# A change to a kernel

A Trainium2 kernel in Tile. Each change is traced through the code before it is run; then its result is given, and at the end why.

## The inputs

From the reference program:

~~~python
D_MODEL = 1024
BATCH = 1
SEQ = 256
DEPTH = 2
HEAD_DIM = 64
N_DIFF_HEADS = 4
DIFF_V_DIM = 2 * HEAD_DIM
DIFF_QK = N_DIFF_HEADS * 2 * HEAD_DIM
DIFF_WIDTH = N_DIFF_HEADS * DIFF_V_DIM
N_FOX_HEADS = 8
FOX_WIDTH = N_FOX_HEADS * HEAD_DIM
N_BUCKETS = 32
MAX_DISTANCE = 128
Q_BLOCK = 128
N_KEYS = 128
N_EXPERTS = N_KEYS * N_KEYS
PEER_HEADS = 8
PEER_TOPK = 16
PEER_QDIM = 256
PEER_HALF = PEER_QDIM // 2
TOKEN_BLOCK = 128
EPS = 1e-6
IN_SIZES = (DIFF_QK, DIFF_QK, DIFF_WIDTH, FOX_WIDTH, FOX_WIDTH, FOX_WIDTH, N_FOX_HEADS, D_MODEL, D_MODEL)
IN_WIDTH = sum(IN_SIZES)
CTX_LEN = 256
GRID_W = 64
N_MOD = 9
D_FF = 2816
FNET_GROUPS = 4
FNET_GROUP_DIM = 128
FNET_DIM = FNET_GROUPS * FNET_GROUP_DIM
NA_HEADS = 8
NA_HEAD_DIM = 64
NA_DIM = NA_HEADS * NA_HEAD_DIM
NA_KH = 8
NA_KW = 16
AB_IN_DIM = FNET_DIM + 3 * NA_DIM
AB_OUT_DIM = FNET_DIM + NA_DIM
MLA_HEADS = 8
MLA_NOPE = 128
MLA_ROPE = 64
MLA_V = 128
MLA_Q_RANK = 384
MLA_KV_RANK = 128
ROPE_BASE = 10000.0
def setup_inputs(seed=0):
    out = dict(first_inputs(seed))
    for name, value in second_inputs(seed + 1).items():
        if name != "x":
            out[name + "_2"] = value
    return out
def setup_inputs(seed=0):
    import zlib
    import numpy as np
    out = dict(_drawn_inputs(seed))
    spreads = {}
    factors = {'b_forget': 2.676,
     'diff_subln_g': 4.432,
     'norm2_g': 6.366,
     'final_norm_g': 2.815,
     'norm_g_2': 8.0,
     'ab_rpb_2': 8.0,
     'mla_g_q_2': 8.0,
     'mla_g_kv_2': 26.296,
     'final_g_2': 7.883}
    for name, (base, spread) in spreads.items():
        noise = np.random.default_rng([zlib.crc32(name.encode()), seed]).standard_normal(out[name].shape)
        drawn = base * np.exp(spread * noise) if base else spread * noise
        out[name] = __import__('jax').numpy.asarray(drawn.astype(out[name].dtype))
    for name, factor in factors.items():
        out[name] = (out[name] * factor).astype(out[name].dtype)
    return out
~~~

## The kernel

This version passes the check below. Parts that the changes do not touch are left out, as marked.

~~~python
import math
from contextlib import ExitStack
import concourse.bass as bass
import concourse.tile as tile
from concourse import mybir
F32 = mybir.dt.float32
F32R = mybir.dt.float32r
U32 = mybir.dt.uint32
AF = mybir.ActivationFunctionType
ALU = mybir.AluOpType
AX = mybir.AxisListType
NEG = -1.0e30
EPS = 1e-6
DEPTH = 2
DFF_CH = 22
ADA = dict(gate=5, norm2=0, na=9, ffn=3, mixe=3)
AHEAD, NAT, NAT0 = 17, 15, 10
SMB, SBB, PSM = 4, 4, (2, 1, 1)
MIXSPLIT = lambda nc, i: None
class Emit:
    def __init__(self, tc, ctx, a):
        self.tc, self.nc, self.ctx, self.a = tc, tc.nc, ctx, a
        nc = self.nc
        self.const = ctx.enter_context(tc.tile_pool(name="const", bufs=1))
        self.ring = ctx.enter_context(tc.tile_pool(name="ring", bufs=1))
        self.ps = ctx.enter_context(tc.tile_pool(name="psum", bufs=4, space=bass.MemoryType.PSUM))
        self.small = ctx.enter_context(tc.tile_pool(name="small", bufs=4))
    def sec(self, n):
        pass
    def phase_psum(self, es, name, **bufs):
        self.pp = es.enter_context(self.tc.tile_pool(name="ps_" + name, bufs=1, space=bass.MemoryType.PSUM,
                                                     reuse_waits="tile"))
        self.pbufs = bufs
    def psum(self, shape, tag):
        return self.pp.tile(shape, F32, tag=tag, name=tag, bufs=self.pbufs[tag])
    def psg(self, shape):
        return self.ps.tile(shape, F32, tag="A", name="A")
    def load(self, src, n):
        raw = self.ring.tile([128, 2048], F32, tag="raw", name="raw", bufs=3)
        self.nc.sync.dma_start(raw[:, :n], src)
        return raw
    def split(self, raw, n, eng=None):
        nc = self.nc
        hi = self.ring.tile([128, 2048], F32R, tag="hi", name="hi", bufs=2)
        lo = self.ring.tile([128, 2048], F32R, tag="lo", name="lo", bufs=2)
        for o in range(0, n, 1024):
            c = slice(o, min(n, o + 1024))
            nc.scalar.activation(hi[:, c], raw[:, c], AF.Copy)
            e = eng[o // 1024] if isinstance(eng, tuple) else eng or nc.vector
            e.tensor_tensor(lo[:, c], raw[:, c], hi[:, c].bitcast(F32), op=ALU.subtract)
        return hi, lo
    def weights(self, src, n, eng=None):
        return self.split(self.load(src, n), n, eng)
    def mm3(self, out, l, r, first, last):
        nc = self.nc
        nc.tensor.matmul(out, l[0], r[0], start=first, stop=False)
        nc.tensor.matmul(out, l[0], r[1], start=False, stop=False)
        nc.tensor.matmul(out, l[1], r[0], start=False, stop=last)
    def hilo(self, hi, lo, src):
        self.nc.scalar.activation(hi, src, AF.Copy)
        self.nc.vector.tensor_tensor(lo, src, hi.bitcast(F32), op=ALU.subtract)
    def rstd(self, ss, n, d):
        nc = self.nc
        m = self.small.tile([128, n], F32, tag="rm%d" % n, name="rm")
        nc.vector.tensor_scalar(m, ss, 1.0 / d, EPS, op0=ALU.mult, op1=ALU.add)
        r = self.small.tile([128, n], F32, tag="rr%d" % n, name="rr")
        nc.gpsimd.tensor_tensor(r, m, self.mhalf[:, :n], op=ALU.pow)
        return r
    def gbcast(self, pool, src, n, tag):
        t = pool.tile([128, n], F32, tag=tag, name=tag)
        self.nc.gpsimd.dma_start(t, src.partition_broadcast(128))
        return t
    def constants(self):
        nc, a, c = self.nc, self.a, self.const
        kp = c.tile([128, 364], F32, name="kpack")
# ... lines 76 to 83 left out
        self.iota = c.tile([128, 128], F32, name="iota")
        nc.gpsimd.iota(self.iota, pattern=[[1, 128]], base=0, channel_multiplier=0,
                       allow_small_or_imprecise_dtypes=True)
        self.ones = c.tile([128, 128], F32, name="ones")
        nc.vector.memset(self.ones, 1.0)
        self.mhalf = c.tile([128, 8], F32, name="mhalf")
        nc.vector.memset(self.mhalf, -0.5)
        self.mods = [c.tile([128, 72, 2], F32, name="mods%d" % l) for l in range(DEPTH)]
    def norm_tok(self, pool, X, g, hT, raw=None):
        nc = self.nc
        xg, dg = {}, []
        for tb in range(2):
            ss = []
            for b in range(2):
                c = slice(512 * b, 512 * b + 512)
                junk = pool.tile([128, 512], F32, tag="nsqj", name="nsqj", bufs=2)
                s_ = self.small.tile([128, 1], F32, tag="ss%d" % b, name="ss")
                nc.scalar.activation(junk, X[:, tb, c], AF.Square, accum_out=s_)
                ss.append(s_)
                xg[tb, b] = pool.tile([128, 512], F32, tag="njunk", name="xg", bufs=4)
                nc.vector.tensor_tensor(xg[tb, b], X[:, tb, c], g[:, c], op=ALU.mult)
            m0 = self.small.tile([128, 1], F32, tag="nm0", name="nm0")
            nc.vector.tensor_scalar(m0, ss[0], 1.0 / 1024, EPS, op0=ALU.mult, op1=ALU.add)
            m = self.small.tile([128, 1], F32, tag="nm1", name="nm1")
            nc.vector.tensor_scalar(m, ss[1], 1.0 / 1024, m0, op0=ALU.mult, op1=ALU.add)
            r = self.small.tile([128, 1], F32, tag="nr1", name="nr1")
            nc.gpsimd.tensor_tensor(r, m, self.mhalf[:, :1], op=ALU.pow)
            d = pool.tile([128, 128], F32, tag="ndiag", name="ndiag", bufs=2)
            nc.vector.tensor_scalar(d, self.ident, r, None, op0=ALU.mult)
            dg.append(d)
        for b in range(2):
            for tb in range(2):
                p = self.psg([128, 4, 128])
                for q in range(4):
                    nc.tensor.matmul(p[:, q, :], xg[tb, b][:, 128 * q:128 * q + 128], dg[tb], start=True, stop=True)
                sl = (slice(None), slice(4 * b, 4 * b + 4), slice(128 * tb, 128 * tb + 128))
                if hT is not None:
                    self.hilo(hT[0][sl], hT[1][sl], p)
                if raw is not None:
                    nc.vector.tensor_copy(raw[sl], p)
    def ada_setup(self):
        nc, a, c = self.nc, self.a, self.const
        self.ada_todo = [(l, nb) for l in range(DEPTH) for nb in range(18)]
        self.sc = c.tile([128, 8, 32], F32, name="adasc")
        nc.vector.memset(self.sc, 0.0)
        nc.scalar.activation(self.sc[:, :, 0:2], self.cv, AF.Silu)
    def ada(self, n):
        for _ in range(min(n, len(self.ada_todo))):
            self.ada_block(*self.ada_todo.pop(0))
    def ada_block(self, l, nb):
        nc, a = self.nc, self.a
        p = self.psg([128, 512])
        for kh in range(2):
            w = self.load(a["ada_w"][l, nb, kh], 2048)
            for cidx in range(4):
                nc.tensor.matmul(p[32 * cidx:32 * cidx + 32, :], self.sc[:, 4 * kh + cidx, :],
                                 w[:, 512 * cidx:512 * cidx + 512], start=kh == 0, stop=kh == 1,
                                 tile_position=(0, 32 * cidx))
        e = self.small.tile([128, 512], F32, tag="adae", name="adae", bufs=2)
        nc.scalar.activation(e, p, AF.Copy)
        p2 = self.psg([128, 4, 2])
        for q in range(4):
            nc.tensor.matmul(p2[:, q, :], e[:, 128 * q:128 * q + 128], self.adasel, start=True, stop=True)
        nc.vector.tensor_tensor(self.mods[l][:, 4 * nb:4 * nb + 4, :], p2,
                                self.adab[:, l, 4 * nb:4 * nb + 4].unsqueeze(2).to_broadcast([128, 4, 2]),
                                op=ALU.add)
    def softmax_rows(self, pool, ps, mask, nk, tag):
        nc = self.nc
        sb = pool.tile([128, 256], F32, tag=tag, name="sb", bufs=SBB)
        mx = pool.tile([128, 1], F32, tag="mx", name="mx", bufs=SMB)
        nc.vector.tensor_tensor_reduce(sb[:, :nk], ps, mask, 1.0, -3.0e38, ALU.add, ALU.max, mx)
        nm = pool.tile([128, 1], F32, tag="nm", name="nm", bufs=SMB)
        nc.vector.tensor_scalar(nm, mx, -1.0, None, op0=ALU.mult)
        s = pool.tile([128, 1], F32, tag="sm", name="sm", bufs=SMB)
        nc.scalar.activation(sb[:, :nk], sb[:, :nk], AF.Exp, bias=nm, accum_out=s)
        r = pool.tile([128, 1], F32, tag="sr", name="sr", bufs=SMB)
        nc.vector.reciprocal(r, s)
        return sb, r
    def mixer1(self, l, X):
        nc, a, tc = self.nc, self.a, self.tc
        lam_init = 0.8 - 0.6 * math.exp(-0.3 * l)
        with ExitStack() as es:
            P = es.enter_context(tc.tile_pool(name="mix%d" % l, bufs=1, reuse_waits="tile"))
            self.phase_psum(es, "mix%d" % l, S=PSM[0], T=PSM[1], Y=PSM[2])
            row = P.tile([128, 1424], F32, name="row")
            (nc.sync if l == 0 else nc.gpsimd).dma_start(row, a["mixrow"][l].partition_broadcast(128))
            g1, lam, subg, bfb = row[:, 0:1024], row[:, 1024:1280], row[:, 1280:1408], row[:, 1408:1424]
            pack = P.tile([128, 2560], F32, name="pack")
            nc.gpsimd.dma_start(pack, a["mixpack"][l])
            biasd = pack[:, 0:1536].rearrange("p (h k) -> p h k", h=4)
            maskf = pack[:, 1536:1920]
            tri = pack[:, 1920:2432].rearrange("p (b k) -> p b k", b=2)
            wffr = pack[:, 2432:2560].rearrange("p (k n) -> p k n", k=8)
            hT = (P.tile([128, 8, 256], F32R, name="hTh"), P.tile([128, 8, 256], F32R, name="hTl"))
            self.sec("m1norm")
            self.norm_tok(P, X, g1, hT)
            lp = P.tile([128, 2, 64], F32, name="lp")
            lv = lam.rearrange("p (a b d) -> p a b d", a=2, b=2)
            nc.vector.tensor_tensor(lp, lv[:, :, 0, :], lv[:, :, 1, :], op=ALU.mult)
            ls2 = P.tile([128, 2], F32, name="ls2")
            nc.vector.tensor_reduce(ls2, lp, axis=AX.X, op=ALU.add)
            nc.scalar.activation(ls2, ls2, AF.Exp)
            nlam = P.tile([128, 1], F32, name="nlam")
# ... lines 187 to 189 left out
            def fm_pair(i):
                w = self.weights(a["w_in_fm"][l, i], 2048, MIXSPLIT(nc, i))
                p = self.psg([128, 2, 256])
                for c in range(2):
                    for k in range(8):
                        o = (c * 8 + k) * 128
                        self.mm3(p[:, c, :], (w[0][:, o:o + 128], w[1][:, o:o + 128]),
                                 (hT[0][:, k, :], hT[1][:, k, :]), k == 0, k == 7)
                return p
            def tm_block(i):
                ps = [self.psg([128, 512]) for _ in range(2)]
                for kh in range(2):
                    w = self.weights(a["w_in_tm"][l, 2 * i + kh], 2048, MIXSPLIT(nc, 4 * i))
                    for tb in range(2):
                        for k4 in range(4):
                            k = 4 * kh + k4
                            ts = slice(128 * tb, 128 * tb + 128)
                            ws = slice(512 * k4, 512 * k4 + 512)
                            self.mm3(ps[tb], (hT[0][:, k, ts], hT[1][:, k, ts]), (w[0][:, ws], w[1][:, ws]),
                                     k == 0, k == 7)
                return ps
            qk = {}
            for nm in ("d", "f"):
                qT = P.tile([128, 4, 256], F32, name="qT" + nm)
                kP = P.tile([128, 4, 2, 256], F32, name="kP" + nm)
                nc.gpsimd.memset(kP[64:128, :, 0, :], 0.0)
                nc.gpsimd.memset(kP[0:64, :, 1, :], 0.0)
                qk[nm] = (qT, kP)
            vtok = {nm: P.tile([128, 2, 512], F32, name="v" + nm) for nm in ("d", "f")}
            self.sec("m1misc")
            def project(gi, nm):
# ... lines 221 to 225 left out
                for i in range(2):
                    p = fm_pair(4 * gi + 2 + i)
                    nc.vector.tensor_copy(kP[0:64, 2 * i:2 * i + 2, 0, :], p[0:64])
                    nc.vector.tensor_copy(kP[64:128, 2 * i:2 * i + 2, 1, :], p[64:128])
                ps = tm_block(gi)
                for tb in range(2):
                    nc.scalar.activation(vtok[nm][:, tb, :], ps[tb], AF.Copy)
            project(0, "d")
            wffh = P.tile([128, 8, 16], F32R, name="wffh")
            wffl = P.tile([128, 8, 16], F32R, name="wffl")
            self.hilo(wffh, wffl, wffr)
            pf = self.psum([128, 2, 16], "Y")
            for tb in range(2):
                for k in range(8):
                    ts = slice(128 * tb, 128 * tb + 128)
                    self.mm3(pf[:, tb, :], (hT[0][:, k, ts], hT[1][:, k, ts]),
                             (wffh[:, k, :], wffl[:, k, :]), k == 0, k == 7)
            sh = [128, 2, 16]
            z = P.tile(sh, F32, name="fz")
            nc.vector.tensor_tensor(z, pf, bfb.unsqueeze(1).to_broadcast(sh), op=ALU.add)
            az = P.tile(sh, F32, name="faz")
            nc.vector.scalar_tensor_tensor(az, z, -1.0, z, op0=ALU.mult, op1=ALU.max)
            ez = P.tile(sh, F32, name="fez")
            nc.scalar.activation(ez, az, AF.Exp, scale=-1.0)
            u1 = P.tile(sh, F32, name="fu1")
            nc.vector.tensor_scalar(u1, ez, 1.0, None, op0=ALU.add)
            d1 = P.tile(sh, F32, name="fd1")
            nc.vector.tensor_scalar(d1, u1, -1.0, None, op0=ALU.add)
            nc.vector.tensor_tensor(d1, ez, d1, op=ALU.subtract)
            ru = P.tile(sh, F32, name="fru")
            nc.vector.reciprocal(ru, u1)
            nc.vector.tensor_tensor(d1, d1, ru, op=ALU.mult)
            lu = P.tile(sh, F32, name="flu")
            nc.scalar.activation(lu, u1, AF.Ln)
            nc.vector.tensor_tensor(lu, lu, d1, op=ALU.add)
            lsg = P.tile([128, 2, 128], F32, name="flsg")
            nc.gpsimd.memset(lsg, 0.0)
            nc.vector.scalar_tensor_tensor(lsg[:, :, 0:16], z, 0.0, lu, op0=ALU.min, op1=ALU.subtract)
            pc = self.psum([128, 256], "Y")
            for tb in range(2):
                nc.tensor.matmul(pc, lsg[:, tb, :], tri[:, tb, :], start=tb == 0, stop=tb == 1)
            cT = P.tile([128, 256], F32, name="fcT")
            nc.scalar.activation(cT, pc, AF.Copy)
            yf = (P.tile([128, 4, 256], F32R, name="yfh"), P.tile([128, 4, 256], F32R, name="yfl"))
            yd = (P.tile([128, 4, 256], F32R, name="ydh"), P.tile([128, 4, 256], F32R, name="ydl"))
            self.sec("diff")
            qT, kP = qk["d"]
            for tb in range(2):
                nk = 128 * (tb + 1)
                ts = slice(128 * tb, 128 * tb + 128)
                po = self.psum([128, 4, 128], "Y")
                for h in range(4):
                    mk = biasd[:, h, 128 * tb:128 * tb + nk] if tb else biasd[:, h, 0:128]
                    p = self.psum([128, 2, 256], "S")
                    e = []
                    for m in range(2):
# ... lines 282 to 284 left out
                    nr = P.tile([128, 1], F32, tag="nr", name="nr", bufs=SMB)
# ... lines 286 to 288 left out
                    nc.vector.scalar_tensor_tensor(w[:, :nk], w[:, :nk], e[0][1], e[1][0][:, :nk],
                                                   op0=ALU.mult, op1=ALU.add)
                    pt = self.psum([128, 2, 128], "T")
                    for kb in range(tb + 1):
                        nc.tensor.transpose(pt[:, kb, :], w[:, 128 * kb:128 * kb + 128], self.ident)
                    wT = P.tile([128, 2, 128], F32, tag="wT", name="wT", bufs=4)
# ... lines 295 to 298 left out
                o = P.tile([128, 4, 128], F32, tag="njunk", name="do", bufs=4)
                nc.scalar.activation(o, po, AF.Copy)
                sq = P.tile([128, 4, 128], F32, tag="njunk", name="dsq", bufs=4)
                nc.vector.tensor_tensor(sq, o, o, op=ALU.mult)
                ss = self.small.tile([128, 4], F32, tag="ss4", name="ss4")
# ... lines 304 to 306 left out
                nc.vector.tensor_tensor(o, o, subg.unsqueeze(1).to_broadcast([128, 4, 128]), op=ALU.mult)
                pt = self.psum([128, 4, 128], "T")
                for h in range(4):
                    nc.tensor.transpose(pt[:, h, :], o[:, h, :], self.ident)
# ... lines 311 to 314 left out
            for tb in range(2):
                nk = 128 * (tb + 1)
                ts = slice(128 * tb, 128 * tb + 128)
                mk = maskf[:, 128 * tb:128 * tb + nk] if tb else maskf[:, 0:128]
                py = self.psum([128, 4, 128], "Y")
                for h in range(8):
                    p = self.psum([128, 256], "S")
                    dl = P.tile([128, 128], F32, tag="fdl", name="fdl", bufs=3)
                    nc.vector.tensor_scalar(dl, cT[:, ts], self.fsel[:, 0:1], self.fsel[:, 2 + h:3 + h],
                                            op0=ALU.mult, op1=ALU.add)
                    dr = P.tile([128, 256], F32, tag="fdr", name="fdr", bufs=3)
# ... lines 326 to 330 left out
                    nc.vector.tensor_scalar(sb[:, :nk], sb[:, :nk], r, None, op0=ALU.mult)
                    pt = self.psum([128, 2, 128], "T")
                    for kb in range(tb + 1):
                        nc.tensor.transpose(pt[:, kb, :], sb[:, 128 * kb:128 * kb + 128], self.ident)
                    wT = P.tile([128, 2, 128], F32, tag="wT", name="wT", bufs=4)
# ... lines 336 to 342 left out
            gab = P.tile([128, 16, 256], F32, name="gab")
            for i in range(8):
                p = fm_pair(8 + i)
                nc.vector.tensor_copy(gab[:, 2 * i:2 * i + 2, :], p)
                if i >= 8 - ADA["gate"]:
                    self.ada(1)
            for i in range(4):
                nc.scalar.activation(gab[:, 4 * i:4 * i + 4, :], gab[:, 4 * i:4 * i + 4, :], AF.Sigmoid)
            self.sec("do")
            mg = (P.tile([128, 8, 256], F32R, name="hTh"), P.tile([128, 8, 256], F32R, name="hTl"))
            td = P.tile([128, 8, 256], F32, name="kPd")
            for j, (nm, y) in enumerate((("w_do", yd), ("w_fo", yf))):
                for half in range(2):
                    w = self.weights(a[nm][l, half], 2048)
                    for q in range(0, 4, 2):
                        m = 4 * half + q
                        p = self.psg([128, 2, 256])
                        for z in range(2):
                            for k in range(4):
# ... lines 362 to 366 left out
                        else:
                            t = P.tile([128, 2, 256], F32, tag="mt", name="mt", bufs=2)
# ... lines 369 to 372 left out
            for dh in range(2):
                ps = [self.psg([128, 512]) for _ in range(2)]
                for kh in range(2):
                    w = self.weights(a["w_out"][l, 2 * dh + kh], 2048)
                    for tb in range(2):
                        ts = slice(128 * tb, 128 * tb + 128)
                        for k4 in range(4):
                            k = 4 * kh + k4
                            ws = slice(512 * k4, 512 * k4 + 512)
                            self.mm3(ps[tb], (mg[0][:, k, ts], mg[1][:, k, ts]), (w[0][:, ws], w[1][:, ws]),
                                     k == 0, k == 7)
                for tb in range(2):
                    xs = X[:, tb, 512 * dh:512 * dh + 512]
                    nc.vector.tensor_tensor(xs, ps[tb], xs, op=ALU.add)
    def peer(self, l, X, native_pairs, ahead):
        nc, a, tc = self.nc, self.a, self.tc
        with ExitStack() as es:
            P = es.enter_context(tc.tile_pool(name="peer%d" % l, bufs=1, reuse_waits="tile"))
            self.phase_psum(es, "peer%d" % l, S=1, T=1, U=2)
            hT = (P.tile([128, 8, 256], F32R, name="phTh"), P.tile([128, 8, 256], F32R, name="phTl"))
            idxT = P.tile([128, 3, 256], F32, name="idxT")
            def u_pair(pi):
                raw = self.load(a["expert_u"][l, pi], 2048)
                p = self.psum([128, 2, 256], "U")
                nat = pi < native_pairs
                if not nat:
                    w = self.split(raw, 2048)
                for c in range(2):
                    for k in range(8):
                        o = (c * 8 + k) * 128
                        if nat:
                            nc.tensor.matmul(p[:, c, :], raw[:, o:o + 128], hF[:, k, :], start=k == 0, stop=k == 7)
                        else:
                            self.mm3(p[:, c, :], (w[0][:, o:o + 128], w[1][:, o:o + 128]),
                                     (hT[0][:, k, :], hT[1][:, k, :]), k == 0, k == 7)
                act = P.tile([128, 2, 256], F32, tag="act", name="act", bufs=ahead)
                nc.scalar.activation(act, p, AF.Gelu)
                return act
            acts = {}
            hF = P.tile([128, 8, 256], F32, name="phF")
            with ExitStack() as es2:
                Q = es2.enter_context(tc.tile_pool(name="topk%d" % l, bufs=1, reuse_waits="tile"))
                g2 = self.gbcast(Q, a["norm2_g"][l], 1024, "g2")
                skT = Q.tile([128, 2, 128], F32, name="skT")
                nc.gpsimd.dma_start(skT, a["sub_keysT"][l])
                self.sec("norm2")
                self.norm_tok(Q, X, g2, hT)
                self.ada(ADA["norm2"])
                self.sec("query")
                S = [Q.tile([128, 16, 128], F32, name="S%d" % tb) for tb in range(2)]
                for i in range(8):
                    w = self.weights(a["w_query"][l, i], 2048, nc.gpsimd)
                    p = self.psg([128, 2, 256])
                    for c in range(2):
                        for k in range(8):
                            o = (c * 8 + k) * 128
                            self.mm3(p[:, c, :], (w[0][:, o:o + 128], w[1][:, o:o + 128]),
                                     (hT[0][:, k, :], hT[1][:, k, :]), k == 0, k == 7)
                    qT = Q.tile([128, 2, 256], F32, tag="qT", name="qT", bufs=2)
                    nc.scalar.activation(qT, p, AF.Copy)
                    p2 = self.psum([128, 2, 2, 128], "S")
                    for tb in range(2):
                        for c in range(2):
                            nc.tensor.matmul(p2[:, tb, c, :], qT[:, c, 128 * tb:128 * tb + 128], skT[:, c, :],
                                             start=True, stop=True)
                    for tb in range(2):
                        nc.scalar.activation(S[tb][:, 2 * i:2 * i + 2, :], p2[:, tb], AF.Copy)
                for b in range(2):
                    ks = slice(4 * b, 4 * b + 4)
                    nc.gpsimd.tensor_tensor(hF[:, ks, :], hT[0][:, ks, :].bitcast(F32), hT[1][:, ks, :].bitcast(F32),
                                            op=ALU.add)
                self.sec("nat0")
                for pi in range(NAT0):
                    acts[pi] = u_pair(pi)
                if l == DEPTH - 1:
                    while self.ada_todo and self.ada_todo[0][0] == 0:
                        self.ada(1)
                self.sec("topk")
                for tb in range(2):
                    V = Q.tile([128, 8, 2, 16], F32, tag="V", name="V", bufs=2)
                    I = Q.tile([128, 8, 2, 16], U32, tag="I", name="I", bufs=2)
                    for hp in range(16):
# ... lines 455 to 458 left out
                        s2 = Q.tile([128, 128], F32, tag="s2", name="s2", bufs=3)
# ... lines 460 to 462 left out
                    If = Q.tile([128, 8, 2, 16], F32, tag="If", name="If", bufs=2)
                    nc.vector.tensor_copy(If, I)
                    C = Q.tile([128, 8, 112], F32, tag="C", name="C", bufs=2)
                    for o, x0, nx, ny in ((0, 0, 4, 16), (64, 4, 12, 4)):
                        sh = [128, 8, nx, ny]
                        nc.vector.tensor_tensor(
                            C[:, :, o:o + nx * ny].rearrange("p h (x y) -> p h x y", x=nx),
                            V[:, :, 0, x0:x0 + nx].unsqueeze(3).to_broadcast(sh),
                            V[:, :, 1, 0:ny].unsqueeze(2).to_broadcast(sh), op=ALU.add)
                    B = Q.tile([128, 8, 16], F32, tag="B", name="B", bufs=2)
                    J = Q.tile([128, 8, 16], U32, tag="J", name="J", bufs=2)
                    for h in range(8):
                        nc.vector.max(B[:, h, 0:8], C[:, h, :])
                        nc.vector.max_index(J[:, h, 0:8], B[:, h, 0:8], C[:, h, :])
                        c2 = Q.tile([128, 112], F32, tag="c2", name="c2", bufs=3)
# ... lines 478 to 480 left out
                    ge = Q.tile([128, 8, 16], F32, tag="ge", name="ge", bufs=2)
                    nc.vector.tensor_tensor(ge, B, B[:, :, 0:1].to_broadcast([128, 8, 16]), op=ALU.subtract)
                    nc.scalar.activation(ge, ge, AF.Exp)
                    gs = self.small.tile([128, 8], F32, tag="gs", name="gs")
# ... lines 485 to 487 left out
                    sel = self.lookup(Q, J, If)
                    pt = self.psum([128, 3, 128], "T")
                    for z, t in enumerate((sel[0], sel[1], ge.rearrange("p h k -> p (h k)"))):
                        nc.tensor.transpose(pt[:, z, :], t, self.ident)
                    nc.scalar.activation(idxT[:, :, 128 * tb:128 * tb + 128], pt, AF.Copy)
            gpool = es.enter_context(tc.tile_pool(name="g%d" % l, bufs=1, reuse_waits="tile"))
            with ExitStack() as es2:
                Q = es2.enter_context(tc.tile_pool(name="gb%d" % l, bufs=1, reuse_waits="tile"))
                G = {}
                for gi in range(2):
                    G[gi] = gpool.tile([128, 32, 32, 8], F32, tag="G", name="G", bufs=2)
                self.sec("gbuild")
                for t0 in range(0, 256, 8):
                    st = Q.tile([128, 2, 32, 8], F32, tag="gst", name="gst", bufs=2)
                    tag = "lo" if (t0 // 8) % 2 else "hi"
                    oh = self.ring.tile([128, 2, 8, 128], F32, tag=tag, name="oh", bufs=2)
                    for hf in range(2):
                        sh = [128, 4, 128]
                        tt = t0 + 4 * hf
                        io = self.iota.unsqueeze(1).to_broadcast(sh)
                        oj, oi = oh[:, 0, 4 * hf:4 * hf + 4, :], oh[:, 1, 4 * hf:4 * hf + 4, :]
                        nc.vector.tensor_tensor(oj, io, idxT[:, 1, tt:tt + 4].unsqueeze(2).to_broadcast(sh),
                                                op=ALU.is_equal)
                        nc.vector.tensor_tensor(oi, io, idxT[:, 0, tt:tt + 4].unsqueeze(2).to_broadcast(sh),
                                                op=ALU.is_equal)
                        ng = 3 if hf else 2
                        sh2 = [128, ng, 128]
                        nc.gpsimd.tensor_tensor(oi[:, 0:ng, :], oi[:, 0:ng, :],
                                                idxT[:, 2, tt:tt + ng].unsqueeze(2).to_broadcast(sh2), op=ALU.mult)
                        for t in range(ng, 4):
                            nc.scalar.activation(oi[:, t, :], oi[:, t, :], AF.Copy, scale=idxT[:, 2, tt + t:tt + t + 1])
                        pg = self.psg([128, 4, 128])
                        for t in range(4):
                            nc.tensor.matmul(pg[:, t, :], oj[:, t, :], oi[:, t, :], start=True, stop=True)
# ... lines 522 to 529 left out
                self.sec("nat1")
                for pi in range(NAT0, native_pairs):
                    acts[pi] = u_pair(pi)
            self.sec("u2")
            for pi in range(native_pairs, min(ahead, 64)):
                acts[pi] = u_pair(pi)
            self.sec("pmain")
            acc = [[self.psg([128, 512]) for _ in range(2)] for _ in range(2)]
            R = es.enter_context(tc.tile_pool(name="pc%d" % l, bufs=2, reuse_waits="tile"))
            for pi in range(64):
                gi, go = divmod(2 * pi, 32)
                if gi >= 2 and go == 0:
                    gt = gpool.tile([128, 32, 32, 8], F32, tag="G", name="G", bufs=2)
                    nc.sync.dma_start(gt, self.gdram[l][gi - 2])
                    G[gi] = gt
                act = acts.pop(pi)
                av = act.rearrange("p c (g t) -> p c g t", t=8)
                nc.vector.tensor_tensor(av, av, G[gi][:, :, go:go + 2, :].rearrange("p g c t -> p c g t"), op=ALU.mult)
                ch = R.tile([128, 2, 256], F32R, tag="ch", name="ch")
                cl = R.tile([128, 2, 256], F32R, tag="cl", name="cl")
                self.hilo(ch, cl, act)
                w = self.weights(a["expert_v"][l, pi], 2048)
                for c in range(2):
                    for tb in range(2):
                        ts = slice(128 * tb, 128 * tb + 128)
                        for dh in range(2):
                            ws = slice(1024 * c + 512 * dh, 1024 * c + 512 * dh + 512)
                            self.mm3(acc[tb][dh], (ch[:, c, ts], cl[:, c, ts]), (w[0][:, ws], w[1][:, ws]),
                                     pi == 0 and c == 0, pi == 63 and c == 1)
                if pi + ahead < 64:
                    acts[pi + ahead] = u_pair(pi + ahead)
            for tb in range(2):
                for dh in range(2):
                    xs = X[:, tb, 512 * dh:512 * dh + 512]
                    nc.vector.tensor_tensor(xs, acc[tb][dh], xs, op=ALU.add)
    def lookup(self, Q, J, If):
        nc = self.nc
        Jv = J.rearrange("p h k -> p (h k)")
        D = Q.tile([128, 4, 128], U32, tag="D", name="D", bufs=2)
# ... lines 569 to 572 left out
        Df = Q.tile([128, 4, 128], F32, tag="Df", name="Df", bufs=2)
        nc.vector.tensor_copy(Df, D)
        nc.vector.tensor_scalar(Df[:, 2, :], Df[:, 2, :], 4.0, None, op0=ALU.add)
        Jf = Q.tile([128, 128], F32, tag="Jf", name="Jf", bufs=2)
        nc.vector.tensor_copy(Jf, Jv)
        nc.vector.tensor_scalar(Jf, Jf, 64.0, None, op0=ALU.is_ge)
        x = Q.tile([128, 2, 128], F32, tag="xy", name="xy", bufs=2)
# ... lines 580 to 582 left out
        sel = []
        sh = [128, 8, 16, 16]
        for z in range(2):
            eq = self.ring.tile(sh, F32, tag=("hi", "lo")[z], name="eq", bufs=2)
            nc.vector.tensor_tensor(eq.rearrange("p h k r -> p (h k) r"),
                                    x[:, z, :].unsqueeze(2).to_broadcast([128, 128, 16]),
                                    self.iota[:, 0:16].unsqueeze(1).to_broadcast([128, 128, 16]), op=ALU.is_equal)
            nc.gpsimd.tensor_tensor(eq, eq, If[:, :, z, :].unsqueeze(2).to_broadcast(sh), op=ALU.mult)
            t = Q.tile([128, 128], F32, tag="sel%d" % z, name="sel", bufs=2)
            nc.vector.tensor_reduce(t, eq.rearrange("p h k r -> p (h k) r"), axis=AX.X, op=ALU.add)
            sel.append(t)
        return sel
    def norm_fm(self, pool, XT, vs, gs, sh, hT):
        nc = self.nc
        for v in vs:
            cs = slice(256 * v, 256 * v + 256)
            for k in range(8):
                sq = self.np_.tile([128, 256], F32, tag="nsq", name="nsq", bufs=4)
# ... lines 601 to 603 left out
                else:
                    nacc = self.np_.tile([128, 256], F32, tag="nsq", name="nacc", bufs=4)
# ... lines 606 to 608 left out
            for k in range(8):
                xr = self.np_.tile([128, 256], F32, tag="nxr", name="nxr", bufs=2)
                nc.vector.tensor_tensor(xr, XT[:, k, cs], rb, op=ALU.mult)
                t = self.np_.tile([128, 256], F32, tag="nt", name="nt", bufs=3)
                nc.scalar.activation(t, xr, AF.Identity, scale=gs[:, k, v:v + 1], bias=sh[:, k, v:v + 1])
                self.hilo(hT[0][:, k, cs], hT[1][:, k, cs], t)
    def rstd_bcast(self, pool, sqs, d):
        nc = self.nc
        pss = self.psum([128, 2, 2], "T")
        n = len(sqs)
        for b in range(2):
# ... lines 620 to 622 left out
        r = self.rstd(pss[:, :, 0], 2, d)
        prb = self.psum([128, 256], "Y")
        for b in range(2):
            dg = self.np_.tile([128, 128], F32, tag="ndg", name="ndg", bufs=2)
# ... lines 627 to 629 left out
    def ffn(self, l, f, XT, hT, n):
        nc, a, tc = self.nc, self.a, self.tc
        with ExitStack() as es:
            P = es.enter_context(tc.tile_pool(name="ffn%d%d" % (l, f), bufs=1, reuse_waits="tile"))
            self.phase_psum(es, "ffn%d%d" % (l, f), D=2, T=1, Y=1)
            vs = (0, 1) if n == 512 else (0,)
            md = self.mods[l]
            i0 = 6 * f
            while self.ada_todo and self.ada_todo[0][0] <= l:
                self.ada(1)
            gs, sh, gt = self.mod_cols(P, l, i0, 2 * f, 0.5)
            self.norm_fm(P, XT, vs, gs, sh, hT)
            self.ada(ADA["ffn"])
            for half in range(2):
                ah = P.tile([128, 11, n], F32R, tag="ah", name="ah")
                al = P.tile([128, 11, n], F32R, tag="al", name="al")
                for j in range(11):
                    w = self.weights(a["ffn_gu"][l, f, 11 * half + j], 2048)
                    pp = [self.psg([128, n]) for _ in range(2)]
                    for z in range(2):
                        for k in range(8):
# ... lines 651 to 653 left out
                    s = P.tile([128, n], F32, tag="fs", name="fs", bufs=2)
                    nc.scalar.activation(s, pp[0], AF.Silu)
                    t = P.tile([128, n], F32, tag="ft", name="ft", bufs=2)
                    nc.vector.tensor_tensor(t, pp[1], s, op=ALU.mult)
                    self.hilo(ah[:, j, :], al[:, j, :], t)
                for m in range(8):
                    w = self.weights(a["ffn_dn"][l, f, half, m], 11 * 128)
                    p = self.psum([128, n], "D")
                    for j in range(11):
                        self.mm3(p, (w[0][:, 128 * j:128 * j + 128], w[1][:, 128 * j:128 * j + 128]),
                                 (ah[:, j, :], al[:, j, :]), j == 0, j == 10)
                    self.residual(XT, m, p, gt, vs)
    def residual(self, XT, m, p, gt, vs):
        for v in vs:
            cs = slice(256 * v, 256 * v + 256)
            self.nc.vector.scalar_tensor_tensor(XT[:, m, cs], p[:, cs], gt[:, m, v:v + 1], XT[:, m, cs],
                                                op0=ALU.mult, op1=ALU.add)
    def mod_cols(self, P, l, i0, gi, gscale):
        nc = self.nc
        md = self.mods[l]
        sh = md[:, 8 * i0:8 * i0 + 8, :]
        gs = self.np_.tile([128, 8, 2], F32, tag="gs", name="gs", bufs=2)
        nc.vector.scalar_tensor_tensor(gs, md[:, 8 * (i0 + 1):8 * (i0 + 2), :], 1.0,
# ... lines 677 to 679 left out
        if gscale != 1.0:
            g2 = self.np_.tile([128, 8, 2], F32, tag="gt", name="gt", bufs=2)
            nc.vector.tensor_scalar(g2, gt, gscale, None, op0=ALU.mult)
            gt = g2
        return gs, sh, gt
    def fm_chunk(self, p, w, c, K, hT, n, cstride=None):
        for k in range(K):
            o = (c * K + k) * 128
            self.mm3(p, (w[0][:, o:o + 128], w[1][:, o:o + 128]), (hT[0][:, k, :n], hT[1][:, k, :n]),
                     k == 0, k == K - 1)
    def attn_probs(self, P, p, nk, scale, bias=None):
        nc = self.nc
        sb = P.tile([128, 512], F32, tag="pe", name="pe", bufs=3)
        mx = P.tile([128, 1], F32, tag="mx", name="mx", bufs=SMB)
        nm = P.tile([128, 1], F32, tag="nm", name="nm", bufs=SMB)
        s = P.tile([128, 1], F32, tag="sm", name="sm", bufs=SMB)
# ... lines 696 to 699 left out
        else:
            m0 = P.tile([128, 1], F32, tag="m0", name="m0")
# ... lines 702 to 704 left out
            s2 = P.tile([128, 1], F32, tag="sm2", name="sm2")
# ... lines 706 to 708 left out
        r = P.tile([128, 1], F32, tag="sr", name="sr", bufs=SMB)
# ... lines 710 to 712 left out
    def probs_T(self, PT, sb, nkb, qb):
        nc = self.nc
        pt = self.psum([128, 4, 128], "T")
        for kb in range(nkb):
            nc.tensor.transpose(pt[:, kb, :], sb[:, 128 * kb:128 * kb + 128], self.ident)
        nc.scalar.activation(PT[:, :nkb, 128 * qb:128 * qb + 128], pt[:, :nkb, :], AF.Copy)
    def mixer_even(self, l, XT, hT):
        nc, a, tc = self.nc, self.a, self.tc
        with ExitStack() as es:
            P = es.enter_context(tc.tile_pool(name="mixe", bufs=1, reuse_waits="tile"))
            self.phase_psum(es, "mixe", S=2, T=1, Y=1)
            gs, sh, gt = self.mod_cols(P, l, 3, 1, 1.0)
            self.norm_fm(P, XT, (0, 1), gs, sh, hT)
            self.ada(ADA["mixe"])
            dft = P.tile([128, 1280], F32, name="dft")
            nc.gpsimd.dma_start(dft, a["k_dft"])
            dftd = dft[:, 0:256]
            dftn = dft[:, 256:1280].rearrange("p (z b n) -> p z b n", z=2, b=2)
            uT = P.tile([128, 4, 512], F32, name="uT")
            qT = P.tile([128, 4, 512], F32, name="nqT")
            kP = P.tile([128, 4, 2, 512], F32, name="nkP")
            nc.gpsimd.memset(kP[64:128, :, 0, :], 0.0)
            nc.gpsimd.memset(kP[0:64, :, 1, :], 0.0)
            v = P.tile([128, 4, 512], F32, name="nv")
            for i in range(6):
                w = self.weights(a["ab_in_fm"][i], 2048)
                for c in range(2):
                    p = self.psg([128, 512])
                    self.fm_chunk(p, w, c, 8, hT, 512)
                    j = (2 * i + c) % 4
                    if i < 2:
                        nc.scalar.activation(uT[:, j, :], p, AF.Copy)
                    elif i < 4:
                        nc.scalar.activation(qT[:, j, :], p, AF.Copy, scale=0.125)
                    else:
                        nc.vector.tensor_copy(kP[0:64, j, 0, :], p[0:64])
                        nc.vector.tensor_copy(kP[64:128, j, 1, :], p[64:128])
            pv = [self.psg([128, 512]) for _ in range(4)]
            for kh in range(2):
                w = self.weights(a["ab_in_v"][kh], 2048)
                for tb in range(4):
                    ts = slice(128 * tb, 128 * tb + 128)
# ... lines 755 to 762 left out
            for g in range(4):
                rt = P.tile([128, 4, 256], F32, tag="rt", name="rt", bufs=2)
                for nb in range(4):
                    p = self.psg([128, 256])
                    nc.tensor.matmul(p, uT[:, g, 128 * nb:128 * nb + 128], dftd, start=True, stop=True)
                    nc.vector.tensor_copy(rt[:, nb, :], p)
                p = self.psg([128, 2, 256])
                for s_ in range(2):
                    for j in range(4):
                        nb, z = divmod(j, 2)
                        nc.tensor.matmul(p[:, s_, :], rt[:, 2 * s_ + nb, 128 * z:128 * z + 128], dftn[:, z, nb, :],
                                         start=j == 0, stop=j == 3)
                yy = p.rearrange("p s n -> p (s n)")
                self.hilo(y[0][:, g, :], y[1][:, g, :], yy)
            self.ada(ADA["na"])
            for c in range(4):
                bias = P.tile([128, 2, 2, 256], F32, tag="nab", name="nab", bufs=2)
# ... lines 780 to 782 left out
                for hh in range(2):
                    h = 2 * c + hh
                    o = 64 * hh
                    PT = P.tile([128, 4, 256], F32, tag="PT", name="PT", bufs=2)
# ... lines 787 to 794 left out
                    PT = P.tile([128, 4, 256], F32, tag="PT", name="PT", bufs=2)
# ... lines 796 to 813 left out
    def rms_split(self, P, ch, nch, n, g, d, dst):
        nc = self.nc
        for b in range(n // 256):
            cs = slice(256 * b, 256 * b + 256)
            sqs = []
            for k in range(nch):
                sq = self.np_.tile([128, 256], F32, tag="nsq", name="nsq", bufs=4)
# ... lines 821 to 823 left out
            for k in range(nch):
                t = self.np_.tile([128, 256], F32, tag="nt", name="nt", bufs=3)
                nc.vector.scalar_tensor_tensor(t, ch[:, k, cs], g[:, k:k + 1], rb, op0=ALU.mult, op1=ALU.mult)
                self.hilo(dst[0][:, k, cs], dst[1][:, k, cs], t)
    def mixer_odd(self, l, XT, hT):
        nc, a, tc = self.nc, self.a, self.tc
        scale = 192.0 ** -0.5
        with ExitStack() as es:
            P = es.enter_context(tc.tile_pool(name="mixo", bufs=1, reuse_waits="tile"))
# ... lines 833 to 835 left out
            mp = P.tile([128, 644], F32, name="mlapack")
# ... lines 837 to 840 left out
            zq = P.tile([128, 3, 256], F32, name="zq")
            zkv = P.tile([128, 1, 512], F32, name="zkv")
            zr = P.tile([128, 512], F32, name="zr")
# ... lines 844 to 852 left out
            cq = (P.tile([128, 3, 256], F32R, name="cqh"), P.tile([128, 3, 256], F32R, name="cql"))
            ckv = (P.tile([128, 1, 512], F32R, name="ckvh"), P.tile([128, 1, 512], F32R, name="ckvl"))
            self.rms_split(P, zkv, 1, 512, gq[:, 3:4], 128, ckv)
            self.rms_split(P, zq, 3, 256, gq[:, 0:3], 384, cq)
            kr = P.tile([128, 2, 512], F32, name="krP")
            nc.gpsimd.memset(kr[64:128, 0, :], 0.0)
            nc.gpsimd.memset(kr[0:64, 1, :], 0.0)
            def rot(dst, src):
                p = self.psum([128, 256], "S")
                nc.tensor.matmul(p, perm, src, start=True, stop=True)
                t = self.np_.tile([128, 256], F32, tag="nsq", name="rott", bufs=4)
                nc.vector.tensor_tensor(t, p, rope[:, 1, :], op=ALU.mult)
                nc.vector.tensor_tensor(dst, src, rope[:, 0, :], op=ALU.mult)
                nc.vector.tensor_tensor(dst, dst, t, op=ALU.add)
            zl = P.tile([128, 256], F32, name="zl")
# ... lines 868 to 872 left out
            kn = P.tile([128, 8, 512], F32, name="kn")
            v = P.tile([128, 4, 1024], F32, name="mv")
            qn = P.tile([128, 8, 256], F32, name="qn")
            qr = P.tile([128, 4, 256], F32, name="qr")
# ... lines 877 to 889 left out
            for i in range(3):
                w = self.weights(a["mla_uq"][i], 1536)
                for c in range(4):
# ... lines 893 to 897 left out
                    else:
                        t = self.np_.tile([128, 256], F32, tag="nt", name="qrr", bufs=3)
# ... lines 900 to 902 left out
            for h in range(8):
                PT = P.tile([128, 4, 256], F32, tag="PT", name="PT", bufs=2)
# ... lines 905 to 921 left out
    def run(self):
        nc, a, tc, ctx = self.nc, self.a, self.tc, self.ctx
        dpool = ctx.enter_context(tc.tile_pool(name="gdram", bufs=1, space=bass.MemoryType.DRAM))
        self.gdram = [dpool.tile([2, 128, 32, 32, 8], F32, name="gd%d" % l) for l in range(DEPTH)]
        with ExitStack() as es:
            P = es.enter_context(tc.tile_pool(name="x", bufs=1))
            X = P.tile([128, 2, 1024], F32, name="X")
# ... lines 929 to 935 left out
            xt_pool = ctx.enter_context(tc.tile_pool(name="xt", bufs=1, side="right"))
            XT = xt_pool.tile([128, 8, 512], F32, name="XT")
            nc.gpsimd.dma_start(XT[:, :, 256:512], a["ctxT"])
            with ExitStack() as es2:
                N = es2.enter_context(tc.tile_pool(name="fin1", bufs=1, reuse_waits="tile"))
                fg = self.gbcast(N, a["final_norm_g"], 1024, "fg")
                self.norm_tok(N, X, fg, None, XT)
        H = ctx.enter_context(tc.tile_pool(name="h2", bufs=1))
        self.np_ = ctx.enter_context(tc.tile_pool(name="n2", bufs=1))
        def hbuf():
            return (H.tile([128, 8, 512], F32R, tag="h2h", name="h2h"), H.tile([128, 8, 512], F32R, tag="h2l", name="h2l"))
# ... lines 947 to 950 left out
        with ExitStack() as es:
            P = es.enter_context(tc.tile_pool(name="fin2", bufs=1, reuse_waits="tile"))
# ... lines 953 to 955 left out
            for k in range(8):
                sq = self.np_.tile([128, 256], F32, tag="nsq", name="nsq", bufs=4)
# ... lines 958 to 960 left out
                else:
                    nacc = self.np_.tile([128, 256], F32, tag="nsq", name="nacc", bufs=4)
# ... lines 963 to 965 left out
            o = P.tile([128, 8, 256], F32, name="o")
# ... lines 967 to 970 left out
def prep(inp):
    import numpy as np
    f = np.float32
    A = {}
    g = {k: np.asarray(v) for k, v in inp.items()}
    def fm(w):
        K, M = w.shape[0] // 128, w.shape[1] // 128
        t = w.reshape(K, 128, M // 2, 2, 128).transpose(2, 1, 3, 0, 4)
        return np.ascontiguousarray(t).reshape(M // 2, 128, 2 * K * 128)
    def tm(w):
        n = w.shape[1] // 512
        t = w.reshape(2, 4, 128, n, 512).transpose(3, 0, 2, 1, 4)
        return np.ascontiguousarray(t).reshape(2 * n, 128, 2048)
# ... lines 984 to 997 left out
        A[n] = g[n]
# ... lines 999 to 1056 left out
    nb = np.where(ok[None], g["ab_rpb_2"][0][:, ri, ci], f(NEG)).astype(f)
# ... lines 1058 to 1091 left out
def fm4(np, w):
    t = w.reshape(4, 128, 2, 4, 128).transpose(2, 1, 3, 0, 4)
    return np.ascontiguousarray(t).reshape(2, 128, 2048)
def kernel(**inputs):
# ... lines 1096 to 1100 left out
    a = {k[3:]: nc.dram_tensor(k, v.shape, mybir.dt.from_np(v.dtype), kind="ExternalInput").ap()
         for k, v in arrays.items()}
    a["out"] = nc.dram_tensor("out", (1024, 256), F32, kind="ExternalOutput").ap()
# ... lines 1104 to 1108 left out
~~~

## The check

Each version is built for the chip and then run in the instruction-level simulator with its race detector on. The run must end, and the outputs must be finite and agree with the reference within bounds. A version can fail by a data race, a semaphore race, a deadlock, NaN or inf, wrong values, a read of memory that it has not written, or a refusal by the build. The simulator fills memory that was never written with NaN and refuses most reads of bytes that still belong to an earlier tile. Tile gives a tile its slot at its first write; tiles of one tag take their slots in the order in which the code first writes them, while other ready work may be reordered; a deadlock over slots is found when the kernel is built. The race detector takes semaphore waits and drains, with what follows from them, as order. Queue order serves between TensorE's matmuls and transposes, except in the row-tile case below; on another engine it does not order a compute instruction's write after an earlier compute instruction's read, whatever the distance. It also counts as data races, when nothing orders them, two engines on one PSUM bank and 32-partition quadrant, reads included; two matmuls from different row tiles of one tiling mode into one bank and quadrant; and two Pool instructions in which different Q7 cores both read or both write the same 16 partitions, the cores being counted from each operand's start partition. A wait on an engine's compute instruction covers its earlier compute instructions. Most reads of SBUF or PSUM bytes last written under another tensor's name are refused, padding included.

## Change 1, to the kernel above

~~~diff
--- before.py
+++ after.py
@@ -13,9 +13,10 @@
 EPS = 1e-6
 DEPTH = 2
 DFF_CH = 22
-ADA = dict(gate=5, norm2=0, na=9, ffn=3, mixe=3)
+ADA = dict(main=5, gate=3, norm2=0, na=9, ffn=3, mixe=3)
 AHEAD, NAT, NAT0 = 17, 15, 10
 SMB, SBB, PSM = 4, 4, (2, 1, 1)
+QSPLIT = lambda nc, i: nc.gpsimd if i >= 2 else None
 MIXSPLIT = lambda nc, i: None
 class Emit:
     def __init__(self, tc, ctx, a):
@@ -421,7 +422,7 @@
                 self.sec("query")
                 S = [Q.tile([128, 16, 128], F32, name="S%d" % tb) for tb in range(2)]
                 for i in range(8):
-                    w = self.weights(a["w_query"][l, i], 2048, nc.gpsimd)
+                    w = self.weights(a["w_query"][l, i], 2048, QSPLIT(nc, i))
                     p = self.psg([128, 2, 256])
                     for c in range(2):
                         for k in range(8):
@@ -556,6 +557,8 @@
                             ws = slice(1024 * c + 512 * dh, 1024 * c + 512 * dh + 512)
                             self.mm3(acc[tb][dh], (ch[:, c, ts], cl[:, c, ts]), (w[0][:, ws], w[1][:, ws]),
                                      pi == 0 and c == 0, pi == 63 and c == 1)
+                if pi % ADA["main"] == ADA["main"] - 1 and l < DEPTH - 1:
+                    self.ada(1)
                 if pi + ahead < 64:
                     acts[pi + ahead] = u_pair(pi + ahead)
             for tb in range(2):
~~~

### Trace

1. Hunks in order.
 - Constants: `ADA` gains `main=5`, and `gate` goes from 5 to 3. `QSPLIT` is new and returns `nc.gpsimd` for i >= 2, else `None`.
 - Query loop: the engine of the `lo` subtract for `w_query` becomes `QSPLIT(nc, i)`. It touches ring tags raw, hi and lo.
 - Expert main loop: `self.ada(1)` is called when `pi % 5 == 4` and `l < DEPTH - 1`. It touches PSUM tag "A", ring tag "raw", small tag "adae", and `mods`.

2. `gate=3`: `if i >= 8 - ADA["gate"]` holds for i = 5, 6, 7, so three blocks are emitted per mixer1 instead of five. Could a later reader miss a block of `mods`? `ffn` drains with `while self.ada_todo and self.ada_todo[0][0] <= l: self.ada(1)` before `mod_cols`, and `peer` at l = 1 drains all layer-0 entries. Fewer early blocks leave no entry unwritten there.

3. `QSPLIT`: for i = 0 and 1 `eng` is None. `e = eng[...] if isinstance(eng, tuple) else eng or nc.vector` then gives VectorE. Is the operand set legal? `raw`, `hi` and `lo` are all SBUF tiles starting at partition 0, the form that `weights(..., 2048)` already gives for `w_w_out`-style loads. No different start quadrants arise. For i = 2..7 the engine is unchanged. Both halves of `lo` (0:1024 and 1024:2048) are still written before `mm3` reads them.

4. Correction of a name in step 3: the comparable load is `self.weights(a["w_out"][l, 2 * dh + kh], 2048)`. The conclusion stands.

5. Main loop, when the call fires. `self.ada_todo` starts with 2 * 18 = 36 entries. The printed l = 0 path takes 3 in mixer1 and `norm2=0` in peer, which leaves 33. Lines 929 to 935 of `run` are left out; nothing printed empties the list before l = 0's peer. The call fires at pi = 4, 9, ..., 59, twelve times at l = 0.

6. PSUM tag "A". `self.ps` has `bufs=4`, and `psg` always uses tag "A". Before the loop: `acc = [[self.psg([128, 512]) for _ in range(2)] for _ in range(2)]`, which is four tiles. All four are first written at pi = 0, c = 0. Their last matmul is at pi = 63, c = 1, and their last reader is `nc.vector.tensor_tensor(xs, acc[tb][dh], xs, op=ALU.add)` after the loop. So all four slots are held from pi = 0 until that add.

 In the old loop, does anything request tag "A"? `u_pair` uses `self.psum(..., "U")`, and `hilo` and `weights` use SBUF. None does.

7. At pi = 4 `ada_block` opens with `p = self.psg([128, 512])`, a fifth tile. Its first write is the `kh == 0` matmul, which needs a slot released by one of the four `acc` tiles, hence by an add after pi = 63. Could the scheduler simply defer this block? Other ready work may pass it, so the question moves to what the block holds meanwhile.

8. Ring tag "raw" has `bufs=3`. The block calls `w = self.load(a["ada_w"][l, nb, kh], 2048)` for kh = 0 and 1. Each raw tile is written by a DMA that depends on nothing in PSUM, and is read only by the block's matmuls. Two of three slots are therefore held until `acc` is released. First writes of one tag keep code order, so these loads cannot be put behind the later `expert_v` and `expert_u` loads.
 - pi = 4: slots 1 and 2 held by ada. `u_pair(4 + ahead)` and the pi = 5 `expert_v` load share slot 3, each released after its split.
 - pi = 5..8: progress continues through slot 3 alone.
 - pi = 9: the second ada block's kh = 0 load takes slot 3. Its reader needs PSUM tag "A" as well. Its kh = 1 load finds no slot.
 - pi = 10: `self.weights(a["expert_v"][l, pi], 2048)` comes behind that load in the raw order and never gets a slot.

9. The cycle: the pi = 10 `expert_v` load waits for raw; raw waits for the ada matmuls; those wait for an "A" slot; "A" waits for the adds after pi = 63; those need pi = 10. Deferral cannot break it. If TensorE instead kept code order, the cycle would already close at pi = 4, where ada's matmul precedes acc's remaining matmuls.

10. Remaining places: `p2 = self.psg([128, 4, 2])` would want yet another "A" slot. The `adae` tile has two buffers and is never reached. `mods[l]` column writes are disjoint from what peer reads. No race or bad value is met before the stall.

11. Weighing: the query engine choice and the smaller gate count close. The fifth tag-"A" tile inside the lifetime of four accumulators, with raw's three slots exhausted at the second call, leaves a cycle on every schedule. The forecast is that slot allocation finds this deadlock at build time.

Verdict before the run: it deadlocks (chance of passing: 2 in 100).

### Result

The version deadlocked.

~~~text
DeadlockException: Deadlock detected!
Tile G_9572 (needed by I-9573, InstDMACopy from kernel.py::544) is waiting for a slot of tag 'G' (without tag= or offset=, a tile's tag is its name) of pool 'g0' (bufs=2); all of that tag's slots are held by G_3672, G_8030.
Tile A_5253 (needed by I-5256, InstMatmult from kernel.py::140) is waiting for a slot of tag 'A' (without tag= or offset=, a tile's tag is its name) of pool 'psum' (bufs=4); all of that tag's slots are held by A_4825, A_4826, A_4827, A_4828.
Tile raw_5761 (needed by I-5762, InstDMACopy from kernel.py::41) is waiting for a slot of tag 'raw' (without tag= or offset=, a tile's tag is its name) of pool 'ring' (bufs=3); all of that tag's slots are held by raw_5254, raw_5260, raw_5755.
Tile ch_6027 (needed by I-6029, InstActivation from kernel.py::61) is waiting for a slot of tag 'ch' (without tag= or offset=, a tile's tag is its name) of pool 'pc0' (bufs=2); all of that tag's slots are held by ch_5835, ch_5931.
If the tiles on a line above must be live at the same time, raise bufs= for their tag or give some of them another tag.
  line 1107, in kernel: with tile.TileContext(nc, schedule_with_timeline_sim=True) as tc, ExitStack() as ctx:
~~~

## Trying a fix

Steps 7 to 9 found it. A_5253 is the first in-loop block's p; A_4825 to A_4828 are acc. raw_5254 and raw_5260 are that block's loads, raw_5755 and raw_5761 the second's. The waits for G and ch are consequences. In-loop blocks need PSUM outside tag "A".

~~~diff
--- before.py
+++ after.py
@@ -129,10 +129,10 @@
         nc.vector.memset(self.sc, 0.0)
         nc.scalar.activation(self.sc[:, :, 0:2], self.cv, AF.Silu)
-    def ada(self, n):
+    def ada(self, n, phase=False):
         for _ in range(min(n, len(self.ada_todo))):
-            self.ada_block(*self.ada_todo.pop(0))
-    def ada_block(self, l, nb):
+            self.ada_block(*self.ada_todo.pop(0), phase)
+    def ada_block(self, l, nb, phase):
         nc, a = self.nc, self.a
-        p = self.psg([128, 512])
+        p = self.psum([128, 512], "S") if phase else self.psg([128, 512])
         for kh in range(2):
             w = self.load(a["ada_w"][l, nb, kh], 2048)
@@ -143,5 +143,5 @@
         e = self.small.tile([128, 512], F32, tag="adae", name="adae", bufs=2)
         nc.scalar.activation(e, p, AF.Copy)
-        p2 = self.psg([128, 4, 2])
+        p2 = self.psum([128, 4, 2], "T") if phase else self.psg([128, 4, 2])
         for q in range(4):
             nc.tensor.matmul(p2[:, q, :], e[:, 128 * q:128 * q + 128], self.adasel, start=True, stop=True)
@@ -559,5 +559,5 @@
                                      pi == 0 and c == 0, pi == 63 and c == 1)
                 if pi % ADA["main"] == ADA["main"] - 1 and l < DEPTH - 1:
-                    self.ada(1)
+                    self.ada(1, True)
                 if pi + ahead < 64:
                     acts[pi + ahead] = u_pair(pi + ahead)
~~~

Tags S and T of the peer pool are last used before the main loop, so each block can finish and free its two raw slots while acc stays live. Both p and p2 fit one bank, and the total stays at 4 + 1 + 1 + 2 = 8 banks. Calls elsewhere keep tag "A". The residual risk is a fault behind the deadlock in the moved blocks or in the left-out lines; the printed dependencies show none. Chance of passing: 90 in 100.

The patched version passed the check.

The patched version passed the check, so building with in-loop blocks on tags "S" and "T" no longer deadlocks, and no second fault showed. It was not run on a chip. The patch cures the fault and keeps all of the change: `QSPLIT`, `gate=3` and the in-loop call. In the loop p and p2 have one slot each. No run tested a hunk alone.

## Why change 1 failed

The rule that decides: slots of one tag go out in code order of first writes, as the check says, and each is held until its tile's last access. A tile whose first write comes inside the life of four tiles on a tag with `bufs=4` must wait for one of them, and here their release waits, through `raw`, on that request.

Before the change no `psg` request fell between the first write of `acc` and the adds into `X`, because the loop's `u_pair` took its PSUM from tag "U".

On a chip. The build stops while the instructions are being ordered, so no program exists and nothing reaches a chip.

The trace in hindsight. The forecast was right, and steps 6 to 9 decided it. The ids agree: 5254 and 5260 are six apart, as are 5755 and 5761, which fits the kh = 0 and kh = 1 loads of two blocks. The load name `w_w_out` in step 3 is false, and step 4 corrects it. Step 9's branch on TensorE code order was conditional; the message shows the second block's loads reached, so the stall came at the later point. Step 5's count of 33 rests partly on left-out lines of `run`, but the deadlock needs only two remaining entries. The patched version keeps the query engine choice and `gate=3`, so neither fails the check there.

To carry over. When a call is moved into a loop, list the pool tags it allocates and compare each with the tiles that stay live across that loop; four accumulators on a four-slot tag leave no slot for a helper. Then check which other slots the stuck helper holds.
